# A change to a kernel

A Trainium2 kernel in raw Bass. Each change is traced through the code before it is run; then its result is given, and at the end why.

## The inputs

From the reference program:

~~~python
D_MODEL = 1024
BATCH = 1
SEQ = 256
DEPTH = 2
HEAD_DIM = 64
A_Q_HEADS = 8
A_KV_HEADS = 2
A_GROUP = A_Q_HEADS // A_KV_HEADS
WINDOW = 128
BLOCK = 128
ROPE_THETA = 500000.0
ROPE_DIM = HEAD_DIM // 4
A_WIDTH = A_Q_HEADS * HEAD_DIM
KV_WIDTH = A_KV_HEADS * HEAD_DIM
B_GROUPS = 8
B_GROUP_DIM = 64
B_WIDTH = B_GROUPS * B_GROUP_DIM
CHUNK = 128
EVEN_IN_WIDTH = A_WIDTH + 2 * KV_WIDTH + 2 * B_WIDTH
EVEN_MIX_WIDTH = A_WIDTH + B_WIDTH
POOL_WINDOWS = (2, 4, 8, 16)
POOL_GROUPS = len(POOL_WINDOWS)
POOL_WIDTH = D_MODEL
POOL_GROUP_DIM = POOL_WIDTH // POOL_GROUPS
MEM_LEN = 256
X_HEADS = 4
X_HEAD_DIM = D_MODEL // X_HEADS
N_EXPERTS = 16
N_EXPERT_GROUPS = 4
EXPERTS_PER_GROUP = N_EXPERTS // N_EXPERT_GROUPS
TOP_K = 2
D_EXPERT = D_MODEL // 2
ALPHA = (2.0 * DEPTH) ** 0.25
BETA = (8.0 * DEPTH) ** -0.25
LN_EPS = 1e-5
GRID_W = 64
CTX_LEN = 256
N_MIXERS = 3
Q_BLOCK = 128
ROPE_BASE = 10000.0
NORM_EPS = 1e-6
DIFF_DH = 64
DIFF_HEADS = D_MODEL // (2 * DIFF_DH)
def setup_inputs(seed=0):
    out = dict(first_inputs(seed))
    for name, value in second_inputs(seed + 1).items():
        if name != "x":
            out[name + "_2"] = value
    return out
def setup_inputs(seed=0):
    import zlib
    import numpy as np
    out = dict(_drawn_inputs(seed))
    spreads = {}
    factors = {'l0_sinks': 8.0,
     'l0_sgu_ln_b': 5.392,
     'ada_b_2': 3.25,
     'norm1_g_2': 8.0,
     'norm2_g_2': 6.848,
     'diff_q_norm_2': 8.0,
     'diff_k_norm_2': 8.0,
     'diff_lambda_q1_2': 64.0,
     'diff_lambda_k1_2': 64.0,
     'diff_lambda_q2_2': 8.0,
     'diff_lambda_k2_2': 8.0,
     'diff_subln_2': 8.0,
     'gqa_q_norm_2': 8.0,
     'gqa_k_norm_2': 8.0}
    for name, (base, spread) in spreads.items():
        noise = np.random.default_rng([zlib.crc32(name.encode()), seed]).standard_normal(out[name].shape)
        drawn = base * np.exp(spread * noise) if base else spread * noise
        out[name] = jnp.asarray(drawn.astype(out[name].dtype))
    for name, factor in factors.items():
        out[name] = (out[name] * factor).astype(out[name].dtype)
    return out
~~~

## The kernel

This version passes the check below. Parts that the changes do not touch are left out, as marked.

~~~python
from contextlib import ExitStack
import math
import numpy as np
import concourse.bass as bass
from concourse import mybir
F32 = mybir.dt.float32
F32R = mybir.dt.float32r
I32 = mybir.dt.int32
ACT = mybir.ActivationFunctionType
ALU = mybir.AluOpType
AXX = mybir.AxisListType.X
P = 128
# ... lines 13 to 15 left out
KC = D // P
# ... lines 17 to 24 left out
LAMBDA_INIT = 0.8 - 0.6 * math.exp(0.0)
TWO_PI = 2.0 * math.pi
PI_HI, PI_MID = 6.28125, float(np.float32(0.0019350051879882812))
PI_LO = TWO_PI - PI_HI - PI_MID
# ... lines 29 to 35 stand in the diff
def gated_tiles(n_f):
    return n_f + n_f // 2
TOTAL = (2 * 24
         + 12 + 4 + gated_tiles(F_FFN // P) + 2
# ... lines 40 to 47 left out
MOE_AT.append(MOE_AT[0] + MOE_TILES + 5 + 20)
# ... lines 49 to 53 left out
class Count:
# ... lines 55 to 59 left out
    def get(self, name):
        return self.n.get(name, 0)
    def add(self, name, k=1):
        self.n[name] = self.get(name) + k
    def at(self, name, offset=0):
        value = self.get(name) + offset
        return value if self.i is None else self.i * self.stride[name] + value
    def enter(self, i):
        self.i, self.entered = i, dict(self.n)
    def lo(self, n, moe):
        vector, value = lo_count(n)
        if self.i is not None:
# ... lines 72 to 74 left out
    def leave(self, iterations):
        self.i = None
        for name, stride in self.stride.items():
            gone = self.get(name) - self.entered.get(name, 0)
            assert gone in (0, stride), (name, gone)
# ... lines 80 to 83 left out
def build(nc, A, out):
    ctx = ExitStack()
    with ctx:
        def sb(name, shape, dt=F32):
            return ctx.enter_context(nc.sbuf_tensor(name, shape, dt))
        def sem(name):
            return ctx.enter_context(nc.semaphore(name))
# ... lines 91 to 95 left out
        X = sb("X", [P, NT, D])
# ... lines 97 to 104 left out
        PB = sb("PB", [P, 4, 512])
        PT = sb("PT", [P, 2, 4, TOK])
# ... lines 107 to 111 left out
        modcol = sb("modcol", [P, 2, 96])
        affA = sb("affA", [P, KC])
        bc = sb("bc", [P, B_COLS])
# ... lines 115 to 117 left out
        cond = sb("cond", [P, 2, KC])
# ... lines 119 to 121 left out
        lam = sb("lam", [P, 4])
# ... lines 123 to 133 left out
        raw_landed = [sem(f"raw_landed{i}") for i in range(RAW)]
        hi_done = sem("hi_done")
        lo_done = sem("lo_done")
        lo_done_v = sem("lo_done_v")
        tile_used = sem("tile_used")
        wb_full, wb_freed = sem("wb_full"), sem("wb_freed")
        y_freed = sem("y_freed")
        o_full = sem("o_full")
        t_full, t_freed = sem("t_full"), sem("t_freed")
        src_ready = sem("src_ready")
        hi_evac = sem("hi_evac")
        aff_ready = sem("aff_ready")
        stat_ready = sem("stat_ready")
        stat_done = sem("stat_done")
        max_ready, exp_done, p_ready = sem("max_ready"), sem("exp_done"), sem("p_ready")
# ... lines 149 to 155 stand in the diff
        route_ready = sem("route_ready")
        gathered_sems = ["slots_made",
                         "x_full", "x_hi", "x_ready",
                         "map_full", "map_ready",
# ... lines 160 to 163 left out
                         "y_full", "own"]
        gs = [{name: sem(f"l{layer}_{name}") for name in gathered_sems} for layer in range(2)]
        result_ready = sem("result_ready")
        out_done = sem("out_done")
        PBf = PB[:, :, :].rearrange("p a b -> p (a b)")
# ... lines 169 to 182 left out
        silu_buf = PBf[:, 0:512].rearrange("p (s t) -> p s t", s=2)
        he_buf = PBf[:, 512:1024].rearrange("p (s t) -> p s t", s=2)
# ... lines 185 to 188 left out
        onehot = PBf[:, 0:512].rearrange("p (e t s) -> p e t s", e=2, t=NT)
        hid_f32 = PBf[:, 512:640].rearrange("p (e s) -> p e s", e=2)
        hid_silu = PBf[:, 640:768].rearrange("p (e s) -> p e s", e=2)
        gu_rows = PBf[:, 1024:1536].rearrange("p (e n) -> p e n", e=2)
# ... lines 193 to 195 left out
        def gate_of(cnd, layer, part):
            lo = layer * 6 * D + part * D
            return mods_d[cnd:cnd + 1, lo:lo + D].rearrange("a d -> (a d)").partition_broadcast(P)
# ... lines 199 to 201 left out
        for part in (2, 5):
            prm_loads.append([(0, gate_of(1, 0, part))])
        prm_loads.append([(0, (A["l0_sgu_ln_g"], A["l0_sgu_ln_b"]))])
        for layer in (0, 1):
            for n in (1, 2, 3):
                prm_loads.append([(0, rowb(A[f"l{layer}_ln{n}_g"])), (1, rowb(A[f"l{layer}_ln{n}_b"]))])
        for layer in (0, 1):
            for part in (2, 5):
                prm_loads.append([(0, gate_of(0, layer, part))])
# ... lines 211 to 217 left out
        def _(sp):
            c = Count()
            def load(pieces, moe=False):
# ... lines 221 to 225 left out
                elif n >= RAW:
                    sp.wait_ge(tile_used, n + 1 - RAW)
                for dst, src in pieces(raw[:, slot, :]):
                    sp.dma_start(dst, src).then_inc(raw_landed[slot], 16)
# ... lines 230 to 325 left out
        def _(pool):
            c = Count()
            def lo():
                n = c.get("tile")
                if not by_vector(n):
                    pool.wait_ge(hi_done, c.at("tile", 1 - N_MOD))
                    nc.gpsimd.tensor_tensor(w_lo[:, n % RING, :], raw[:, n % RAW, :],
                                            w_hi[:, n % RING, :].bitcast(F32), ALU.subtract).then_inc(lo_done, 1)
# ... lines 334 to 351 left out
        def _(pe):
# ... lines 353 to 379 left out
            def transpose_src(n=1):
                c.add("src", n)
                pe.wait_ge(src_ready, c.get("src"))
            def to_at(src):
                for t in range(NT):
                    transpose_src()
                    for h in range(2):
                        bank = wb_wait()
                        for j in range(4):
                            k = 4 * h + j
                            ins = pe.transpose(bank[:, j * P:(j + 1) * P], src[:, t, k * P:(k + 1) * P], ident[:, :])
                        ins.then_inc(wb_full, 1)
                at_wait()
# ... lines 393 to 417 left out
            def gated(n_f, moe=False):
# ... lines 419 to 428 left out
                def dn(first, last):
# ... lines 430 to 433 left out
                    for j in range(2):
                        for t in range(NT):
                            s_hi = he_hi[:, f0 + j, t * P:(t + 1) * P]
                            s_lo = he_lo[:, f0 + j, t * P:(t + 1) * P]
                            for n in range(2):
                                at = j * D + n * 512
                                ins = parts(PS[:, 2 * ((pair + n) % 2) + t, :], s_hi, s_lo, hi[:, at:at + 512],
                                            lo[:, at:at + 512], first and j == 0, last and j == 1)
# ... lines 442 to 445 left out
                def step(first=False):
                    gu()
                    gu()
                    dn(first, False)
# ... lines 450 to 458 left out
            def attention(n, s_groups, scores, n_chunks, pv):
# ... lines 460 to 474 left out
                for it in range(n + 3):
                    if it < n:
                        for g in range(s_groups):
                            bank = wb_wait()
                            scores(it, g, bank).then_inc(wb_full, 1)
# ... lines 480 to 487 left out
                return PS[:, 2 * pair, :]
            def to_cols(srcs):
                for at in range(0, len(srcs), 4):
                    bank = wb_wait()
# ... lines 492 to 498 stand in the diff
            def mod_cols(layer):
                pe.wait_ge(mod_in, 32 * (layer + 1))
                bank = wb_wait()
                pe.transpose(bank[:, 0:96], mod_staged[layer], ident[0:96, 0:96]).then_inc(wb_full, 1)
            for j in range(len(mod_groups)):
                bank = wb_wait()
                for h in range(2):
                    n = c.get("tile")
                    pe.wait_ge(raw_landed[n % RAW], 32 * (n // RAW + 1))
                    for kk in range(4):
                        k = 4 * h + kk
                        ins = pe.matmul(bank[0:2, :], cond[:, :, k], raw[:, n % RAW, kk * 512:(kk + 1) * 512],
# ... lines 511 to 514 left out
            def diff(path):
                nk = TOK * (1 + path)
                to_at(H)
# ... lines 518 to 535 left out
                if path:
                    pe.wait_ge(kv_in, 32)
                attention(16, 2, scores, lambda i: nk // P, pv)
                to_at(H)
                gemm(2)
                to_at(H)
                gated(F_FFN // P)
            def gqa_kv_cols(t, first):
                return [H[:, t, first + j * P:first + (j + 1) * P] for j in range(2)]
            diff(0)
            mod_cols(1)
            to_at(H)
# ... lines 548 to 551 left out
            def cross(layer):
                to_at(H)
                gemm_t(4)
                gemm(2)
                to_at(X)
# ... lines 557 to 577 left out
            def moe(layer):
                to_at(X)
# ... lines 580 to 583 left out
                ins.then_inc(wb_full, 1)
                transpose_src()
                bank = wb_wait()
                for t in range(NT):
                    ins = pe.transpose(bank[:, t * N_EXP:(t + 1) * N_EXP], PBf[0:N_EXP, t * P:(t + 1) * P],
                                       ident[0:N_EXP, 0:N_EXP])
                ins.then_inc(wb_full, 1)
# ... lines 591 to 597 left out
                ins.then_inc(wb_full, 1)
# ... lines 599 to 606 left out
            def experts_gathered(layer):
# ... lines 608 to 628 left out
                def gu():
                    n = q.get("gu")
                    hi, lo = tile_wait(True)
                    if n % 4 == 0:
                        value = n // 4 + 1
                        pe.wait_ge(g["x_ready"], value if q.i is None else q.i * 2 + value)
# ... lines 635 to 652 left out
                def down():
# ... lines 654 to 656 left out
                    pe.wait_ge(g["hidden_ready"], value if q.i is None else q.i * 8 + value)
# ... lines 658 to 713 left out
                pe.sem_inc(wb_full, N_EXP // 2)
            def experts_dense():
                for e2 in range(N_EXP // 2):
# ... lines 717 to 722 left out
                    ins.then_inc(wb_full, 1)
                gated(N_EXP * F_EXPERT // P, True)
            for layer in range(2):
                to_at(X)
                if layer == 0:
                    pe.wait_ge(tab_landed, 16 * 5)
# ... lines 729 to 755 left out
                    for t in range(NT):
# ... lines 757 to 761 left out
                        ins.then_inc(wb_full, 1)
# ... lines 763 to 766 left out
                else:
                    gemm(2)
                    transpose_src()
                    pe.wait_ge(tab_landed, 16 * 6)
                    for j2 in range(4):
# ... lines 772 to 776 left out
                        ins.then_inc(wb_full, 1)
# ... lines 778 to 792 left out
            to_at(H)
# ... lines 794 to 817 left out
            to_at(H)
            gated(F_FFN // P)
        @block.scalar
        def _(act):
            c = Count()
            def split():
# ... lines 824 to 826 left out
                act.wait_ge(raw_landed[n % RAW], use if i is None else i * (32 * LOOP_TILES // RAW) + use)
                if n >= N_MOD + RING:
                    used = n - RING + 1
                    act.wait_ge(tile_used, used if i is None else i * LOOP_TILES + used)
# ... lines 831 to 839 left out
            def full():
                ahead()
                c.add("full")
                act.wait_ge(wb_full, c.get("full"))
            def bank():
                b = PS[:, 4 + c.get("wb") % 4, :]
                c.add("wb")
                return b
            def prm():
# ... lines 849 to 852 left out
                for j, src in prm_loads[n]:
                    if isinstance(src, tuple):
                        for m, s in enumerate(src):
                            act.dma_start(PRM[:, 0, m * 512:(m + 1) * 512], rowb(s)).then_inc(prm_landed, 16)
                    else:
                        act.dma_start(PRM[:, j, :], src).then_inc(prm_landed, 16)
                c.add("prm")
            def stat():
                ahead()
                c.add("stat")
                act.wait_ge(stat_ready, c.get("stat"))
            def root(ap):
                stat()
# ... lines 866 to 882 stand in the diff
            def plain(n):
                c.add("full", n)
                c.add("wb", n)
            def gated(n_f, moe):
                def gu():
# ... lines 888 to 890 left out
                    nc.scalar.activation(silu_buf[:, f % 2, :], bank()[:, 0:TOK], ACT.Silu).then_inc(silu_done, 1)
                    c.add("tile")
                    c.add("gu")
                    if moe:
                        c.add("he32")
                        v = c.get("he32")
                        act.wait_ge(he_f32, v if c.i is None else c.i * 8 + v)
# ... lines 898 to 909 left out
                with act.Fori(0, loops) as i:
# ... lines 911 to 914 left out
                    assert c.get("split") - before[0] == LOOP_TILES
# ... lines 916 to 921 left out
            def attention(n, s_groups, nk, kind, scale, o_at=None, evac=None, chunks=None):
                def e(i):
# ... lines 924 to 926 left out
                    c.add("full", s_groups)
                    for g in range(s_groups):
# ... lines 929 to 932 left out
                        if kind == "sink":
                            nc.scalar.activation(s[:, 2:3], bc[:, B_SINK + i % 8:B_SINK + i % 8 + 1], ACT.Exp, bias=s[:, 0:1])
                            ins = nc.scalar.activation(p, p, ACT.Exp, bias=s[:, 0:1], accum_out=s[:, 1:2])
                        else:
                            ins = nc.scalar.activation(p, b[:, 0:w], ACT.Exp, bias=s[:, 0:1], scale=scale, accum_out=s[:, 1:2])
                    ins.then_inc(exp_done, 1)
                def copy_t(i):
# ... lines 940 to 944 left out
                    if kind in ("cross", "gqa"):
                        h, t = divmod(i, 2)
                        dst = PT[:, h % 2, 0:k, t * P:(t + 1) * P]
                    else:
                        dst = PT[:, i % 2, 0:k, 0:P]
                    nc.scalar.activation(dst, b[:, 0:k * P].rearrange("p (k q) -> p k q", k=k), ACT.Copy).then_inc(t_freed, 1)
                for it in range(n + 3):
# ... lines 952 to 957 left out
                    if 0 <= it - 3 < n and o_at and o_at(it - 3):
                        c.add("o")
                        act.wait_ge(o_full, c.get("o"))
                        hi_of(*evac(it - 3))
            def experts_gathered(layer):
# ... lines 963 to 982 left out
                def hidden():
# ... lines 984 to 986 left out
                    nc.scalar.activation(hid_silu[:, n % 2, :], PS[:, 4 + n % 2, 2 * P:2 * P + SLOTS], ACT.Silu)\
                        .then_inc(g["hidden_silu"], 1)
                def outputs():
# ... lines 990 to 992 left out
                    nc.scalar.activation(o_parts[0].rearrange("p (m n) -> p m n", m=2), PS[:, 6:8, :], ACT.Identity,
                                         scale=st[:, p, 0:1]).then_inc(g["o_hi"], 1)
                def step(m, first=False, last=False):
                    if m % 2 == 0 and not first:
# ... lines 997 to 1010 left out
                step(0, first=True)
                steps, loops = steps_of(N_EXP * F_EXPERT // P)
                with act.Fori(0, loops) as i:
# ... lines 1014 to 1018 left out
                    assert c.get("split") - before == LOOP_TILES
# ... lines 1020 to 1026 left out
                outputs()
                act.sem_inc(silu_done, N_EXP * F_EXPERT // P)
                act.sem_inc(he_hi_done, N_EXP * F_EXPERT // P)
            def o_bank():
# ... lines 1031 to 1036 stand in the diff
                    nc.scalar.activation(H[:, t, D:2 * D], X[:, t, :], ACT.Square, accum_out=ms[:, t:t + 1]).then_inc(act_step, 1)
                    c.add("own")
                    act.wait_ge(act_step, 1 + c.get("own"))
                    nc.scalar.activation(ms[:, 2 + t:3 + t], ms[:, t:t + 1], ACT.Sqrt, scale=1.0 / D, bias=ms[:, 4:5])\
                        .then_inc(stat_done, 1)
            loads = [(ident[:, :], A["c_ident"]), (colin[C_LAT:C_LAT + 8, :], A["c_2"].rearrange("a (k p) -> (a k) p", p=P)),
# ... lines 1043 to 1047 left out
                     (bc[:, B_SINK:B_SINK + 8], rowb(A["l0_sinks"])),
                     (bc[:, B_RBIAS:B_RBIAS + 16], rowb(A["router_bias"])),
                     (bc[:, B_DQ:B_DQ + 64], rowb(A["diff_q_norm_2"][0])),
                     (bc[:, B_DK:B_DK + 64], rowb(A["diff_k_norm_2"][0])),
                     (bc[:, B_SUB:B_SUB + 128], rowb(A["diff_subln_2"][0])),
                     (bc[:, B_GQ:B_GQ + 128], rowb(A["gqa_q_norm_2"][0])),
                     (bc[:, B_GK:B_GK + 128], rowb(A["gqa_k_norm_2"][0])),
                     (bc[:, B_LAM:B_LAM + 64], rowb(A["diff_lambda_q1_2"][0])),
                     (bc[:, B_LAM + 64:B_LAM + 128], rowb(A["diff_lambda_k1_2"][0])),
                     (bc[:, B_LAM + 128:B_LAM + 192], rowb(A["diff_lambda_q2_2"][0])),
                     (bc[:, B_LAM + 192:B_LAM + 256], rowb(A["diff_lambda_k2_2"][0])),
                     (bc[:, B_INVF:B_INVF + 8], rowb(A["c_invf"])),
                     (rw[:, :, :], A["router_w"].rearrange("(k p) n -> p k n", p=P)),
                     (pos_i[:, :], A["positions"][0].rearrange("(t p) -> p t", p=P))]
            bias = A["ada_b_2"].rearrange("l n -> (l n)")
            for layer, rows in enumerate(mod_rows):
                col0 = layer * 6 * D
# ... lines 1065 to 1080 stand in the diff
                stat()
                col0 = layer * 6 * D
                for buf, at, n in mod_rows[layer]:
                    act.dma_start(mods_d[:, col0:col0 + n], buf[0:2, at:at + n]).then_inc(mod_out, 16)
                    col0 += n
            def mod_from_dram(layer):
                act.wait_ge(mod_out, (32, 80)[layer])
                for cnd in range(2):
                    act.dma_start(mod_staged[layer][48 * cnd:48 * cnd + 48, :], mods_rows[layer, cnd]).then_inc(mod_in, 16)
            tiles(N_MOD // 2)
            mod_to_dram(0)
# ... lines 1092 to 1102 stand in the diff
            def diff(path):
                nk = TOK * (1 + path)
                if path:
                    act.dma_start(KT[:, :, 0:TOK], kd_d).then_inc(kv_in, 16)
                    act.dma_start(V[:, 0:2, :], vd_d).then_inc(kv_in, 16)
# ... lines 1108 to 1114 stand in the diff
                    heads(8)
                tiles(4)
                plain(8)
                if not path:
                    ahead()
                    c.add("stat")
                    act.wait_ge(stat_ready, c.get("stat"))
# ... lines 1122 to 1125 left out
                c.add("o", 4)
                heads(8)
                to_at()
                c.add("y", 2)
# ... lines 1130 to 1143 stand in the diff
            plain(NT)
            ahead()
            c.add("stat")
            act.wait_ge(stat_ready, c.get("stat"))
# ... lines 1148 to 1150 left out
            act.dma_start(X[:, :, :], A["x"][0].rearrange("(t p) d -> p t d", p=P)).then_inc(x_landed, 16)
            act.dma_start(TAB[:, :], A["c_masks"]).then_inc(tab_landed, 16)
            for q in range(4):
                act.dma_start(sgu_raw[:, 2 * q:2 * q + 2, :], A["l0_sgu_w"][2 * q:2 * q + 2].rearrange("g t s -> t g s"))\
                    .then_inc(tab_landed, 16)
            def norm():
                for _ in range(NT):
                    root(mv[:, 0:1])
            for layer in range(2):
                to_at()
                if layer == 0:
                    prm()
                    c.add("y", 4)
                    stat()
                    nc.scalar.activation(trig[:, 2:4, :, :], trig[:, 2:4, :, :], ACT.Sin).then_inc(stat_done, 1)
                    tiles(7)
                    for t in range(NT):
                        stat()
                        nc.scalar.activation(H[:, t, 768:1792], H[:, t, 768:1792], ACT.Gelu_apprx_tanh).then_inc(stat_done, 1)
# ... lines 1170 to 1178 left out
                    for t in range(NT):
                        full()
                        hi_of(at_hi[:, 4:8, t * P:(t + 1) * P], bank().rearrange("p (k q) -> p k q", k=4))
                else:
                    c.add("y", 2)
                    act.dma_start(V[:, 0:2, :], A["c_band"]).then_inc(tab_landed, 16)
                    tiles(4)
                    for j2 in range(4):
                        full()
                        hi_of(at_hi[:, 2 * j2:2 * j2 + 2, :], bank().rearrange("p (k t) -> p k t", k=2))
                    tiles(1)
                    for g in range(4):
# ... lines 1191 to 1194 left out
                        hi_of(at_hi[:, 2 * g:2 * g + 2, :], PBf[:, 0:512].rearrange("p (k t) -> p k t", k=2))
                act.dma_start(H[:, :, 0:D], A["mem"][0].rearrange("(t p) d -> p t d", p=P)).then_inc(x_landed, 16)
# ... lines 1197 to 1199 left out
                to_at()
                norm()
# ... lines 1202 to 1204 left out
                to_at()
# ... lines 1206 to 1212 left out
                norm()
                prm()
                to_at()
                plain(2)
                stat()
                nc.scalar.activation(rt[:, 1, :, :], rt[:, 1, :, :], ACT.Exp).then_inc(stat_done, 1)
# ... lines 1219 to 1232 left out
                assert c.get("split") == split_to
                norm()
            diff(1)
            act.dma_start(KT[:, 0:2, 0:TOK], kg_d).then_inc(kv_in, 16)
            act.dma_start(V[:, 0:2, 0:TOK], vg_d).then_inc(kv_in, 16)
# ... lines 1238 to 1244 stand in the diff
                tiles(2)
                heads((4, 4, 2)[n])
            plain(3 * NT)
            attention(16, 1, lambda i: 512, "gqa", 128 ** -0.5, o_at=lambda i: i % 4 == 3, chunks=lambda i: 4,
                      evac=lambda i: (at_hi[:, 2 * (i // 4):2 * (i // 4) + 2, :], o_bank().rearrange("p (k q) -> p k q", k=2)))
            c.add("y", 2)
# ... lines 1251 to 1257 stand in the diff
        def _(dve):
            c = Count()
            def D1(ins):
                ins.then_inc(dve_step, 1)
                c.add("step")
                dve.wait_ge(dve_step, c.get("step"))
# ... lines 1264 to 1270 left out
            def full():
                c.add("full")
                dve.wait_ge(wb_full, c.get("full"))
            def bank():
                b = PS[:, 4 + c.get("wb") % 4, :]
                c.add("wb")
                return b
# ... lines 1278 to 1280 left out
            def lo_of(dst, src, hi):
                return dve.tensor_tensor(dst, src, hi.bitcast(F32), ALU.subtract)
            def done():
                c.add("done")
                dve.wait_ge(stat_done, c.get("done"))
            def lo_tile(n):
                assert by_vector(n)
                value = n + 1 - N_MOD
                dve.wait_ge(hi_done, value if c.i is None else c.i * LOOP_TILES + value)
# ... lines 1290 to 1295 left out
            def ask(ins):
                ins.then_inc(stat_ready, 1)
                c.add("ask")
                dve.wait_ge(stat_ready, c.get("ask"))
            def ready(ins):
                ins.then_inc(src_ready, 1)
                c.add("src")
                dve.wait_ge(src_ready, c.get("src"))
# ... lines 1304 to 1307 left out
                return PS[:, 2 * (pair % 2) + t, :]
            def to_at(A8=None, B8=None):
                quarters = [(t, h) for t in range(NT) for h in range(2)]
                freed_before = c.get("wb")
# ... lines 1312 to 1321 stand in the diff
                                                    ALU.mult, ALU.add)
                        ins.then_inc(aff_ready, 1)
                        c.add("aff")
                        banks[j] = tmp
                def lo(j):
                    t, h = quarters[j]
                    sl = (slice(None), slice(4 * h, 4 * h + 4), slice(t * P, (t + 1) * P))
                    hi_wait()
                    lo_of(at_lo[sl], banks[j], at_hi[sl]).then_inc(wb_freed, 1)
                    dve.wait_ge(wb_freed, freed_before + j + 1)
                for j in range(len(quarters) + 1):
                    if j < len(quarters):
                        scale(j)
                    if j:
                        lo(j - 1)
# ... lines 1337 to 1340 left out
            def prm_wait():
                n = c.get("prm")
                need = sum(sum(len(s) if isinstance(s, tuple) else 1 for _, s in prm_loads[j]) for j in range(n + 1))
                dve.wait_ge(prm_landed, 16 * need)
                c.add("prm")
            def layer_norm_tiles(signal=True):
                prm_wait()
                for t in range(NT):
                    mean_var(t)
                    D1(dve.tensor_copy(hs[:, 0, 0:1], mv[:, 0:1]))
                    ask(dve.tensor_scalar(mv[:, 0:1], mv[:, 1:2], LN_EPS, None, ALU.add))
                    done()
                    D1(dve.reciprocal(mv[:, 1:2], mv[:, 0:1]))
                    D1(dve.tensor_scalar(X[:, t, :], X[:, t, :], hs[:, 0, 0:1], mv[:, 1:2], ALU.subtract, ALU.mult))
                    D1(dve.tensor_tensor(X[:, t, :], X[:, t, :], PRM[:, 0, :], ALU.mult))
                    (ready if signal else D1)(dve.tensor_tensor(X[:, t, :], X[:, t, :], PRM[:, 1, :], ALU.add))
                if signal:
                    dve.wait_ge(src_ready, c.get("src"))
# ... lines 1359 to 1374 left out
            def residual_gate(per_pair, to_rms=True):
                prm_wait()
                order = [(p, t) for p in range(2) for t in range(NT)] if per_pair else [(p, t) for t in range(NT) for p in range(2)]
                first, gated_by, last_of_pair = c.get("y"), {}, {p: max(j for j, o in enumerate(order) if o[0] == p) for p in range(2)}
                seen = set()
                for j in range(len(order) + 1):
                    if j < len(order):
# ... lines 1382 to 1385 left out
                        ins = dve.tensor_tensor(PBf[:, j * 512:(j + 1) * 512], ybank(first + p, t),
# ... lines 1387 to 1395 left out
                    if j:
# ... lines 1397 to 1399 left out
                        ins = dve.tensor_tensor(x, x, PBf[:, (j - 1) * 512:j * 512], ALU.add)
                        if p == 1 and to_rms:
                            ins.then_inc(stat_ready, 1)
                            c.add("ask")
# ... lines 1404 to 1408 left out
            def rms_to_h(asked=False):
                if not asked:
                    for _ in range(NT):
                        ask(dve.tensor_copy(hs[:, 0, 0:1], hs[:, 0, 0:1]))
# ... lines 1413 to 1416 left out
            def affine_of(cnd, layer, norm):
                first = cnd * 48 + (0 if norm == 0 else 24)
# ... lines 1419 to 1433 left out
            def settled():
                dve.wait_ge(dve_step, c.get("step"))
                dve.wait_ge(stat_ready, c.get("ask"))
# ... lines 1437 to 1471 left out
            def gated(n_f, moe):
                def gu(e):
# ... lines 1474 to 1481 left out
                    if moe:
# ... lines 1483 to 1485 left out
                        dve.wait_ge(he_f32, v if c.i is None else c.i * 8 + v)
# ... lines 1487 to 1511 left out
            def attention(n, s_groups, nk, kind, scale, o_at, o_evac):
                t0 = c.get("t")
                def m(i):
                    w = nk(i)
                    for g in range(s_groups):
                        full()
                        b = bank()
                        s = st[:, (s_groups * i + g) % 8, :]
                        if kind == "sink":
# ... lines 1521 to 1527 left out
                            D1(dve.tensor_reduce(s[:, 3:4], p, AXX, ALU.max))
                            ins = dve.tensor_scalar(s[:, 0:1], s[:, 3:4], bc[:, B_SINK + h:B_SINK + h + 1], -1.0, ALU.max, ALU.mult)
                        else:
                            D1(dve.tensor_reduce(s[:, 3:4], b[:, 0:w], AXX, ALU.max))
                            ins = dve.tensor_scalar(s[:, 0:1], s[:, 3:4], -scale, None, ALU.mult)
                    ins.then_inc(max_ready, 1)
                def norm(i):
# ... lines 1535 to 1537 left out
                    if kind == "diff":
# ... lines 1539 to 1544 left out
                        D1(dve.tensor_scalar(p1, p1, s1[:, 2:3], lam[:, 2:3], ALU.mult, ALU.mult))
# ... lines 1546 to 1558 left out
                for it in range(n + 3):
                    if it < n:
                        m(it)
                    if 0 <= it - 1 < n:
                        norm(it - 1)
# ... lines 1564 to 1571 left out
            for small in (hs[:, :, :], mv[:, :], lam[:, :]):
                D1(dve.memset(small, 0.0))
            D1(dve.memset(ms[:, 4:5], RMS_EPS))
            dve.wait_ge(setup_landed, 16 * N_SETUP)
            full()
            hi_wait()
            D1(lo_of(rw_lo[:, :, :], rw[:, :, :], rw_hi[:, :, :]))
            dve.wait_ge(act_step, 1)
            freed(dve.tensor_copy(col[:, :], bank()[:, 0:C_ROWS]))
            def mod_cols(layer):
# ... lines 1582 to 1587 stand in the diff
                if j % 12 == 11:
                    ask(dve.tensor_copy(hs[:, 0, 0:1], hs[:, 0, 0:1]))
# ... lines 1590 to 1606 stand in the diff
                if path:
                    rms_to_h()
                to_at(a, b8)
                if path:
                    dve.wait_ge(tab_landed, 16 * 7)
                for n in range(4):
                    y_to([H[:, t, n * 512:(n + 1) * 512] for t in range(NT)])
                    settled()
                    head_norm(8, 64, n * 512, (B_DQ, B_DK)[n // 2], signal=n == 3 and not path)
                    if path:
                        axial(8, 64, n * 512, signal=n == 3)
                for n in range(2):
                    y_to([V[:, 2 * path + u, n * 512:(n + 1) * 512] for u in range(NT)])
                settled()
                for t in range(NT):
                    for j in range(4):
                        if j < 2:
                            cols_out(QT[:, 4 * j:4 * j + 4, t * P:(t + 1) * P])
                        else:
                            k0 = path * TOK + t * P
                            cols_out(KT[:, 4 * j - 8:4 * j - 4, k0:k0 + P])
                dve.wait_ge(wb_freed, c.get("wb"))
                if not path:
                    ask(dve.tensor_copy(hs[:, 0, 0:1], hs[:, 0, 0:1]))
# ... lines 1631 to 1637 left out
                head_norm(8, P, 0, B_SUB, signal=True)
                to_at()
                residual_gate(2)
                a, b8 = affine_of(1 - path, 0, 1)
                rms_to_h(asked=True)
                to_at(a, b8)
# ... lines 1644 to 1649 left out
            to_at(a, b8)
# ... lines 1651 to 1666 left out
            ask(dve.tensor_copy(hs[:, 0, 0:1], hs[:, 0, 0:1]))
            def cross(layer):
                dve.wait_ge(x_landed, 16 * (3 + layer))
# ... lines 1670 to 1672 left out
                to_at()
# ... lines 1674 to 1679 left out
                to_at()
# ... lines 1681 to 1742 left out
            def experts_gathered(layer):
# ... lines 1744 to 1747 left out
                own = dict(n=0)
                def chain(ins):
                    own["n"] += 1
                    ins.then_inc(g["own"], 1)
                    dve.wait_ge(g["own"], own["n"] if q.i is None else q.i * own["stride"] + own["n"])
# ... lines 1753 to 1779 left out
                def outputs():
# ... lines 1781 to 1783 left out
                    dve.scalar_tensor_tensor(o_parts[1].rearrange("p (m n) -> p m n", m=2), PS[:, 6:8, :], st[:, p, 0:1],
                                             o_parts[0].bitcast(F32).rearrange("p (m n) -> p m n", m=2),
                                             ALU.mult, ALU.subtract).then_inc(g["o_ready"], 1)
# ... lines 1787 to 1847 left out
            for layer in range(2):
                if layer == 0:
                    dve.wait_ge(x_landed, 32)
# ... lines 1851 to 1853 left out
                if layer == 0:
# ... lines 1855 to 1870 left out
                    dve.wait_ge(tab_landed, 16 * 5)
# ... lines 1872 to 1958 left out
            dve.wait_ge(tab_landed, 16 * 8)
# ... lines 1960 to 2004 left out
def constants():
# ... lines 2006 to 2008 left out
    own = np.where(i[None, :] <= i[:, None], 0.0, -1e30)
# ... lines 2010 to 2040 left out
~~~

## The check

Each version is built for the chip and then run in the instruction-level simulator with its race detector on. The run must end, and the outputs must be finite and agree with the reference within bounds. A version can fail by a data race, a semaphore race, a deadlock, NaN or inf, wrong values, a read of memory that it has not written, or a refusal by the build. The simulator fills memory that was never written with NaN and refuses most reads of bytes that still belong to an earlier tile.

## Change 1, to the kernel above

~~~diff
--- before.py
+++ after.py
@@ -29,7 +29,8 @@
 ROUND = 12582912.0
 C_LAT, C_CTX, C_N1, C_N2, C_POOL, C_SGUB, C_ROWS = 0, 8, 16, 32, 48, 56, 64
 B_SINK, B_RBIAS, B_DQ, B_DK, B_SUB, B_GQ, B_GK, B_LAM, B_INVF, B_COLS = 0, 8, 24, 88, 152, 280, 408, 536, 792, 800
-N_SETUP = 26
+N_COLIN = 7
+N_SETUP = 19
 SLOTS = 64
 T_IOTA, T_FOLD, T_COLS = 384, 448, 512
 PAIR = dict(made=2, slots=2, gu=8, hidden=8, down=4, spread=2)
@@ -149,7 +150,8 @@
         silu_done, he_f32, he_hi_done, he_ready = sem("silu_done"), sem("he_f32"), sem("he_hi_done"), sem("he_ready")
         dve_step = sem("dve_step")
         act_step = sem("act_step")
-        setup_landed, x_landed, tab_landed, prm_landed = sem("setup_landed"), sem("x_landed"), sem("tab_landed"), sem("prm_landed")
+        colin_landed, setup_landed, x_landed, tab_landed, prm_landed = \
+            sem("colin_landed"), sem("setup_landed"), sem("x_landed"), sem("tab_landed"), sem("prm_landed")
         prm_used = sem("prm_used")
         mod_out, mod_in = sem("mod_out"), sem("mod_in")
         kv_out, kv_in = sem("kv_out"), sem("kv_in")
@@ -492,7 +494,7 @@
                     for j, s in enumerate(srcs[at:at + 4]):
                         ins = pe.transpose(bank[:, j * P:(j + 1) * P], s, ident[:, :])
                     ins.then_inc(wb_full, 1)
-            pe.wait_ge(setup_landed, 16 * N_SETUP)
+            pe.wait_ge(colin_landed, 16 * N_COLIN)
             bank = wb_wait()
             pe.transpose(bank[:, 0:C_ROWS], colin[0:C_ROWS, :], ident[0:C_ROWS, 0:C_ROWS]).then_inc(wb_full, 1)
             pe.wait_ge(act_step, 1)
@@ -866,17 +868,28 @@
                 nc.scalar.activation(ap, ap, ACT.Sqrt).then_inc(stat_done, 1)
             def hi_of(dst, src):
                 nc.scalar.activation(dst, src, ACT.Copy).then_inc(hi_evac, 1)
-            def to_at(affine=False):
+            def to_at(affine=None):
                 for t in range(NT):
                     for h in range(2):
                         dst = at_hi[:, 4 * h:4 * h + 4, t * P:(t + 1) * P]
-                        if affine:
+                        if affine is not None and h:
+                            full()
+                            b = bank().rearrange("p (k t) -> p k t", k=4)
+                            tmp = PBf[:, (2 * t + 1) * 512:(2 * t + 2) * 512].rearrange("p (k t) -> p k t", k=4)
+                            for k in range(4):
+                                ins = nc.scalar.activation(tmp[:, k, :], b[:, k, :], ACT.Identity, scale=affA[:, 4 + k:5 + k],
+                                                           bias=affine[:, 4 + k:5 + k])
+                            ins.then_inc(act_step, 1)
+                            c.add("own")
+                            act.wait_ge(act_step, 1 + c.get("own"))
+                            hi_of(dst, tmp)
+                        elif affine is not None:
                             ahead()
                             bank()
                             c.add("full")
                             c.add("aff")
                             act.wait_ge(aff_ready, c.get("aff"))
-                            hi_of(dst, PBf[:, h * 512:(h + 1) * 512].rearrange("p (k t) -> p k t", k=4))
+                            hi_of(dst, PBf[:, 2 * t * 512:(2 * t + 1) * 512].rearrange("p (k t) -> p k t", k=4))
                         else:
                             full()
                             hi_of(dst, bank().rearrange("p (k t) -> p k t", k=4))
@@ -1031,6 +1044,9 @@
                 b = PS[:, 2 * (c.get("y") % 2), :]
                 c.add("y")
                 return b
+            def shifts(cnd, layer, norm):
+                first = cnd * 48 + 24 * norm
+                return modcol[:, layer, first:first + 8]
             def rms():
                 for t in range(NT):
                     stat()
@@ -1065,16 +1081,18 @@
                 for buf, at, n in rows:
                     loads.append((buf[0:2, at:at + n], bias[col0:col0 + n].partition_broadcast(2)))
                     col0 += n
-            assert len(loads) == N_SETUP
-            for dst, src in loads:
+            assert len(loads) == N_COLIN + N_SETUP
+            for dst, src in loads[:N_COLIN]:
+                act.dma_start(dst, src, allow_slow_non_contiguous=True).then_inc(colin_landed, 16)
+            c.add("full")
+            act.wait_ge(wb_full, 1)
+            b = bank()
+            nc.scalar.activation(cond[:, :, :], b[:, 0:16].rearrange("p (c k) -> p c k", c=2), ACT.Silu).then_inc(act_step, 1)
+            for dst, src in loads[N_COLIN:]:
                 act.dma_start(dst, src, allow_slow_non_contiguous=True).then_inc(setup_landed, 16)
             act.dma_start(X[:, :, :], A["ctx_2"][0].rearrange("(t p) d -> p t d", p=P)).then_inc(x_landed, 16)
             act.wait_ge(setup_landed, 16 * N_SETUP)
             nc.scalar.activation(rw_hi[:, :, :], rw[:, :, :], ACT.Copy).then_inc(hi_evac, 1)
-            c.add("full")
-            act.wait_ge(wb_full, 1)
-            b = bank()
-            nc.scalar.activation(cond[:, :, :], b[:, 0:16].rearrange("p (c k) -> p c k", c=2), ACT.Silu).then_inc(act_step, 1)
             c.add("split", N_MOD)
             c.add("wb", 24)
             def mod_to_dram(layer):
@@ -1092,11 +1110,11 @@
             mod_from_dram(0)
             tiles(4)
             rms()
+            stat()
+            nc.scalar.activation(lam[:, 0:2], lam[:, 0:2], ACT.Exp).then_inc(stat_done, 1)
             tiles(N_MOD // 2 - 4)
             mod_to_dram(1)
             plain(1)
-            stat()
-            nc.scalar.activation(lam[:, 0:2], lam[:, 0:2], ACT.Exp).then_inc(stat_done, 1)
             mod_from_dram(1)
             def heads(n):
                 root(hs[:, 1, 0:NT * n])
@@ -1108,7 +1126,7 @@
                     act.dma_start(TAB[:, 0:256].rearrange("p (t c) -> p t c", t=NT),
                                   A["c_ax64"].rearrange("(t p) c -> p t c", p=P)).then_inc(tab_landed, 16)
                     rms()
-                to_at(True)
+                to_at(shifts(1 - path, 0, 0))
                 prm()
                 for _ in range(4):
                     tiles(2)
@@ -1130,14 +1148,14 @@
                 tiles(4)
                 rms()
                 prm()
-                to_at(True)
+                to_at(shifts(1 - path, 0, 1))
                 c.add("y", 2)
                 gated(F_FFN // P, False)
             c.add("y", 6)
             diff(0)
             plain(1)
             rms()
-            to_at(True)
+            to_at(shifts(1, 1, 0))
             c.add("y", 1)
             tiles(2)
             heads(2)
@@ -1238,7 +1256,7 @@
             act.dma_start(TAB[:, :].rearrange("p (t c) -> p t c", t=NT),
                           A["c_ax128"].rearrange("(t p) c -> p t c", p=P)).then_inc(tab_landed, 16)
             rms()
-            to_at(True)
+            to_at(shifts(0, 1, 0))
             c.add("y", 3)
             prm()
             for n in range(3):
@@ -1251,7 +1269,7 @@
             tiles(4)
             rms()
             prm()
-            to_at(True)
+            to_at(shifts(0, 1, 1))
             c.add("y", 2)
             gated(F_FFN // P, False)
         @block.vector
@@ -1312,10 +1330,15 @@
                 banks = []
                 def scale(j):
                     h = quarters[j][1]
+                    tmp = PBf[:, j * 512:(j + 1) * 512].rearrange("p (k t) -> p k t", k=4)
+                    if A8 is not None and h == 1:
+                        c.add("full")
+                        bank()
+                        banks.append(tmp)
+                        return
                     full()
                     banks.append(bank().rearrange("p (k t) -> p k t", k=4))
                     if A8 is not None:
-                        tmp = PBf[:, j % 2 * 512:(j % 2 + 1) * 512].rearrange("p (k t) -> p k t", k=4)
                         for i in range(4):
                             k = 4 * h + i
                             ins = dve.tensor_scalar(tmp[:, i, :], banks[j][:, i, :], A8[:, k:k + 1], B8[:, k:k + 1],
@@ -1582,6 +1605,16 @@
                 full()
                 freed(dve.tensor_copy(modcol[:, layer, :], bank()[:, 0:96]))
                 dve.wait_ge(wb_freed, c.get("wb"))
+            def lambda_column():
+                for j in range(2):
+                    l0 = B_LAM + 128 * j
+                    D1(dve.tensor_tensor(bc[:, l0:l0 + 64], bc[:, l0:l0 + 64], bc[:, l0 + 64:l0 + 128], ALU.mult))
+                    D1(dve.tensor_reduce(lam[:, j:j + 1], bc[:, l0:l0 + 64], AXX, ALU.add))
+                ask(dve.tensor_scalar(lam[:, 3:4], lam[:, 0:1], 1.0, None, ALU.mult))
+                done()
+                D1(dve.tensor_tensor(lam[:, 2:3], lam[:, 1:2], lam[:, 0:1], ALU.subtract))
+                D1(dve.tensor_scalar(lam[:, 2:3], lam[:, 2:3], -LAMBDA_INIT, None, ALU.add))
+                D1(dve.tensor_scalar(bc[:, B_SUB:B_SUB + 128], bc[:, B_SUB:B_SUB + 128], 1.0 - LAMBDA_INIT, None, ALU.mult))
             for j, group in enumerate(mod_groups):
                 tiles(2)
                 freed(dve.tensor_tensor(group, group, bank()[0:2, :], ALU.add))
@@ -1590,17 +1623,9 @@
                 if j == 13:
                     dve.wait_ge(x_landed, 16)
                     rms_to_h()
+                    lambda_column()
                 if j == MOD_COLS_AT:
                     mod_cols(0)
-            for j in range(2):
-                l0 = B_LAM + 128 * j
-                D1(dve.tensor_tensor(bc[:, l0:l0 + 64], bc[:, l0:l0 + 64], bc[:, l0 + 64:l0 + 128], ALU.mult))
-                D1(dve.tensor_reduce(lam[:, j:j + 1], bc[:, l0:l0 + 64], AXX, ALU.add))
-            ask(dve.tensor_scalar(lam[:, 3:4], lam[:, 0:1], 1.0, None, ALU.mult))
-            done()
-            D1(dve.tensor_tensor(lam[:, 2:3], lam[:, 1:2], lam[:, 0:1], ALU.subtract))
-            D1(dve.tensor_scalar(lam[:, 2:3], lam[:, 2:3], -LAMBDA_INIT, None, ALU.add))
-            D1(dve.tensor_scalar(bc[:, B_SUB:B_SUB + 128], bc[:, B_SUB:B_SUB + 128], 1.0 - LAMBDA_INIT, None, ALU.mult))
             def diff(path):
                 nk = TOK * (1 + path)
                 a, b8 = affine_of(1 - path, 0, 0)
~~~

### Trace

1. Hunks in order.
 - Constants: `N_COLIN = 7`, `N_SETUP` 26 to 19.
 - New semaphore `colin_landed`.
 - PE waits `16 * N_COLIN` on it before transposing `colin`.
 - ACT `to_at` takes a shift AP. For h=1 ACT itself does scale and shift from the PSUM bank into `PBf`, using `affA`, `modcol`, `act_step` and "own". For h=0 it reads `PBf[:, 2*t*512 ...]`.
 - New `shifts` slices `modcol`.
 - ACT setup: seven loads, then `cond`, then the other loads.
 - ACT: the `Exp` on `lam` moves to just after the first `rms()`.
 - Six `to_at(True)` calls become `to_at(shifts(...))`.
 - DVE `scale(j)`: `tmp` is slot j of four, and h=1 only counts.
 - DVE: the lambda block becomes `lambda_column()`, called at j == 13.

2. Do loads 0 to 6 hold everything PE reads first? `loads` starts with `ident` and `C_LAT`. Five lines are left out, then 14 printed entries run from `B_SINK` to `pos_i`. The bias loads match the DMAs of `mod_to_dram`, and `mod_out` thresholds `(32, 80)` give 2 + 3 = 5. So 26 - 2 - 14 - 5 = 7 - 2 = 5 entries are unprinted. Five column names remain: `C_CTX, C_N1, C_N2, C_POOL, C_SGUB`. The index ranges 0, 8, 16, 32, 48, 56, 64 cover all 64 rows. The count fits; the entries' text is left out. The wait is for 112, all seven full increments, as the Trainium skill's DMA page requires of a shared count.

3. Can the new setup order hang? ACT issues 7 DMAs, then `act.wait_ge(wb_full, 1)`. PE needs only `colin_landed` and a bank that nobody has yet taken. Its transpose raises `wb_full` to 1. ACT writes `cond`, raises `act_step` to 1, and then issues 19 DMAs. PE waits for `act_step` 1 and goes on to the mod matmuls, which read `cond` and `raw`. No cycle.

4. Does anyone lose the setup ordering through PE's dropped wait? DVE keeps `dve.wait_ge(setup_landed, 16 * N_SETUP)`, so the group bias rows and `bc` are landed for it. ACT waits the same before `rw_hi`. PE reads `ident`, which is among the first seven. The router weights reach PE much later, behind DVE and ACT signals. Bank 4 is read by ACT for `cond` and by DVE for `col`. DVE's read follows `dve.wait_ge(act_step, 1)`, so the two do not collide; the PSUM page makes two engines in one bank and quadrant an error.

5. Counts in affine `to_at`, NT=2.
 - DVE j=0: `full()`, four `tensor_scalar` into slot 0, `aff_ready` +1.
 - j=1: "full" and "wb" +1, no wait, `banks` gets slot 1; then `lo(0)`.
 - j=2: as j=0 into slot 2, then `lo(1)`. j=3: counted, then `lo(2)`. Trip 4: `lo(3)`.
 - ACT: t=0,h=0 adds wb, full and aff 1, reading slot 0; h=1 adds full and wb, slot 1; t=1 gives slot 2 with aff 2, then slot 3.
 
 Both sides count four full, four wb, two aff. `hi_evac` still gets four increments.

6. Is slot j the same on both engines, and in bounds? ACT uses `2*t*512` and `(2*t+1)*512`, and j = 2t + h. The top is 2048, the size of `PB` [P, 4, 512]. Yes.

7. Does DVE read slot 1 too early, or free the bank early? `lo(1)` begins with `hi_wait()`. ACT raises that count only in `hi_of(dst, tmp)`, issued after its `act_step` wait on the last of the four activations, and ScalarE's queue is strict FIFO. So the bank reads and slot writes are finished before `wb_freed` rises. Within ACT, `tmp` is written and then read behind an explicit wait, so no same-engine stale read arises.

8. Is `act_step` met by a wrong increment? `cond` gives 1; every later increment adds one "own", and the wait is `1 + c.get("own")`. After the first two `rms` tiles own=2; the first h=1 quarter waits for 4, and the count reaches 1+2+1=4. Only ACT increments it in the printed code.

9. Are `affA` and `modcol` ready for ACT? At t=0, ACT first passes `aff_ready`, raised by DVE after instructions using the same scale and shift tensors. Next overwrite of `affA`: a later `affine_of`, after `lo(3)` has waited for ACT's last `hi_evac`. Lines 1419 to 1433 are left out, so that A8 is `affA` and B8 is the raw shift cannot be read there. `affA` is [P, KC], and `first = cnd * 48 + (0 if norm == 0 else 24)` equals the `24 * norm` of `shifts`. The printed `affine_of(1 - path, 0, 1)` matches `shifts(1 - path, 0, 1)`.

10. Operands: `activation` reading fp32 PSUM with [P,1] SBUF scale and bias is legal and computes `func(scale * in + bias)`, the same formula as mult, add. ACT reads one bank while DVE reads the next one in `4 + wb % 4`, so no collision.

11. Does the larger span of `PBf` clobber live data?
 - Before diff's second affine, `residual_gate` uses all four 512 slots on DVE. ACT's first write is behind `aff_ready`, later in DVE's order.
 - Afterwards `gated` writes `silu_buf` in slot 0 after PE's gate matmul, which needs the completed at tiles and so all `lo` reads.
 - `mod_rows` buffers are not printed; a buffer in slots 2 or 3 would share bytes with DVE's j=2 write, but ACT's wait on `mod_out` 80 and the `hi_wait()` in `lo(0)` put that write behind its outgoing DMA. The old DVE code already wrote slots 0 and 1 at that point with no wait on `mod_out`. Nothing printed places a `mod_rows` buffer in the upper half.

12. The previous `at_hi` readers: the h=1 write waits on `wb_full` from a PE transpose issued after PE's earlier gemm, and matmuls complete in program order. Closed.

13. The lambda move. DVE asks: one at j=11, two in `rms_to_h` at j=13, one in `lambda_column`, one at j=23. ACT: `mod_to_dram(0)` one, `rms()` two, the `Exp` one, `mod_to_dram(1)` one. Same sequence. `stat_done` goes rms 2, Exp 1, and DVE's `done()` takes them in that order. ACT's `tiles(24)` covers j 0 to 11 and `tiles(4)` covers 12 and 13, so the place agrees.

14. Could the moved `stat()` split too early through `ahead()`? It stands at the same tile count as the `stat()` calls of the preceding `rms()`, so it meets the same lookahead point. `bc` is landed before the loop and `lam` was cleared earlier; `Exp` follows the ask behind both reductions. `plain(1)` still counts the bank of `mod_cols(0)`.

15. Weighing: no fault found. The riskiest access is ACT's write of `PBf` slots 1 and 3 and its read of `affA`; `act.wait_ge(aff_ready, c.get("aff"))` orders it after DVE, and `hi_wait()` in `lo` orders DVE after it. Residual risk lies in the left-out `affine_of` and `mod_rows`. The forecast is a pass.

Verdict before the run: it passes the check (chance of passing: 89 in 100).

### Result

The version passed the check.

## Why change 1 passed

A near version failed with a data race:

~~~text
RaceCondition: Single-core race (core 0)
WRITE(PB) without proper synchronization with prior op READ(PB) which is DVE instruction #59, but this WRITE is only synchronized with DVE instructions through #58.
Prior Instruction I-15609 : DVE TensorTensor wait:S[hi_evac]>=3 out=[dt.float32r@at_lo_set+1024:[[2048, 128], [256, 4], [1, 128]]] in=[dt.float32@PB_set+512:[[2048, 128], [1, 512]], dt.float32@at_hi_set+1024:[[2048, 128], [256, 4], [1, 128]]] op=AluOpType.subtract  update:S[wb_freed]++1
[cut]
~~~

From that version to this one:

~~~diff
--- before.py
+++ after.py
@@ -876,5 +876,5 @@
                             full()
                             b = bank().rearrange("p (k t) -> p k t", k=4)
-                            tmp = PBf[:, 512:1024].rearrange("p (k t) -> p k t", k=4)
+                            tmp = PBf[:, (2 * t + 1) * 512:(2 * t + 2) * 512].rearrange("p (k t) -> p k t", k=4)
                             for k in range(4):
                                 ins = nc.scalar.activation(tmp[:, k, :], b[:, k, :], ACT.Identity, scale=affA[:, 4 + k:5 + k],
@@ -890,5 +890,5 @@
                             c.add("aff")
                             act.wait_ge(aff_ready, c.get("aff"))
-                            hi_of(dst, PBf[:, h * 512:(h + 1) * 512].rearrange("p (k t) -> p k t", k=4))
+                            hi_of(dst, PBf[:, 2 * t * 512:(2 * t + 1) * 512].rearrange("p (k t) -> p k t", k=4))
                         else:
                             full()
@@ -1331,5 +1331,5 @@
                 def scale(j):
                     h = quarters[j][1]
-                    tmp = PBf[:, h * 512:(h + 1) * 512].rearrange("p (k t) -> p k t", k=4)
+                    tmp = PBf[:, j * 512:(j + 1) * 512].rearrange("p (k t) -> p k t", k=4)
                     if A8 is not None and h == 1:
                         c.add("full")
~~~

The place most easily broken is ACT's new write of the scaled h=1 quarter into `PBf`. DVE runs `scale(j)` before `lo(j - 1)`. It therefore raises `aff_ready` for j=2 before `lo(1)` has read the t=0, h=1 quarter. When ACT passes that wait and reaches t=1, h=1, nothing printed orders it after `lo(1)`. The fourth transpose's bank is a different one, so `wb_full` gives no such order either.

In the passing version `(2 * t + 1) * 512` puts that write in slot 3, while `lo(1)` reads slot 1. DVE's `j * 512` names the same slots, and `hi_wait()` holds `lo(3)` until ACT has filled slot 3. In a later call slots 1 and 3 are rewritten only behind an `aff_ready` that DVE raises after the earlier `lo(3)` and its `wb_freed` wait.

The near version used `PBf[:, 512:1024]` for both t. Its message names the DVE read of `PB_set+512` into `at_lo_set+1024`, behind `hi_evac` 3: one increment for `rw_hi`, two for j=0 and j=1, so `lo(1)`. It is DVE #59, and the write is ordered only through #58, likely the j=2 scaling. The cut message does not print the writer; it is likely ACT's t=1 activation. The rule comes from the code's order and the message.

The trace in hindsight. The forecast was right. Step 6 decided it, matching ACT's `2*t*512` and `(2*t+1)*512` to j = 2t + h within 2048 columns; step 7 added that `hi_wait()` holds each read until its slot is filled. The trace did not spell out that `lo(1)` trails the second `aff_ready`, which is why, with no further wait, the two h=1 quarters need different slots, though its step 5 order shows it.

One count is false: step 1 says that six `to_at(True)` calls change, but the diff changes five. Nothing later in the trace rests on that count.

Steps 2, 9 and 11 rested on left-out lines: the five unprinted loads, `affine_of`, and where the `mod_rows` buffers lie. The pass settles these doubts for the simulated run; it settles nothing about the chip.

To carry over. When a producer moves to another engine, check each reuse of a scratch slot against the last read by the old engine: a signal that the reader raises before that read does not cover it, as with `scale(j)` ahead of `lo(j - 1)`.
